# A change to a kernel

A Trainium2 kernel in Tile. Each change is traced through the code before it is run; then its result is given, and at the end why.

## The inputs

From the reference program:

~~~python
D_MODEL = 1024
BATCH = 1
SEQ = 512
DEPTH = 1
N_HEADS = 8
HEAD_DIM = 64
ATTN_WIDTH = N_HEADS * HEAD_DIM
Q_BLOCK = 128
CONV_WIDTH = D_MODEL // 2
CONV_KERNEL = 31
N_EXPERTS = 32
TOP_K = 4
D_EXPERT = D_MODEL
SWIGLU_LIMIT = 7.0
SWIGLU_ALPHA = 1.702
MOE_BLOCK = 128
RMS_EPS = 1e-5
LN_EPS = 1e-5
N_MOD = 6
COL_SIZES = (CONV_WIDTH, CONV_WIDTH,
             ATTN_WIDTH, ATTN_WIDTH, ATTN_WIDTH,
             N_HEADS,
             D_MODEL, D_MODEL)
IN_COLS = sum(COL_SIZES)
kernel_name = "hybrid_conv_fox_moe_block"
_drawn_inputs = setup_inputs
def setup_inputs(seed: int = 0) -> dict:
    key = jax.random.key(seed)
    ks = jax.random.split(key, 24)
    f32 = jnp.float32
    L, D = DEPTH, D_MODEL
    def nrm(k, shape, fan_in, mult=1.0):
        return jax.random.normal(k, shape, f32) * (mult * fan_in ** -0.5)
    return {
        "x": jax.random.normal(ks[0], (BATCH, SEQ, D), f32),
        "c": jax.random.normal(ks[1], (BATCH, D), f32),
        "w_ada": nrm(ks[2], (L, D, N_MOD * D), D, 0.5),
        "b_ada": 0.02 * jax.random.normal(ks[3], (L, N_MOD * D), f32),
        "norm1_g": 1.0 + 0.05 * jax.random.normal(ks[4], (L, D), f32),
        "w_in": nrm(ks[5], (L, D, IN_COLS), D),
        "b_forget": jax.random.uniform(ks[6], (L, N_HEADS), f32, 1.0, 4.0),
        "conv_w": nrm(ks[7], (L, CONV_KERNEL, CONV_WIDTH), CONV_KERNEL),
        "conv_b": 0.02 * jax.random.normal(ks[8], (L, CONV_WIDTH), f32),
        "conv_ln_g": 1.0 + 0.05 * jax.random.normal(ks[9], (L, CONV_WIDTH), f32),
        "conv_ln_b": 0.02 * jax.random.normal(ks[10], (L, CONV_WIDTH), f32),
        "w_conv_out": nrm(ks[11], (L, CONV_WIDTH, D), CONV_WIDTH),
        "w_attn_out": nrm(ks[12], (L, ATTN_WIDTH, D), ATTN_WIDTH),
        "w_out": nrm(ks[13], (L, D, D), D),
        "norm2_g": 1.0 + 0.05 * jax.random.normal(ks[14], (L, D), f32),
        "w_router": nrm(ks[15], (L, D, N_EXPERTS), D),
        "b_router": 0.01 * jax.random.normal(ks[16], (L, N_EXPERTS), f32),
        "w_exp_in": nrm(ks[17], (L, N_EXPERTS, D, 2 * D_EXPERT), D),
        "b_exp_in": 0.02 * jax.random.normal(ks[18], (L, N_EXPERTS, 2 * D_EXPERT), f32),
        "w_exp_out": nrm(ks[19], (L, N_EXPERTS, D_EXPERT, D), D_EXPERT),
        "b_exp_out": 0.02 * jax.random.normal(ks[20], (L, N_EXPERTS, D), f32),
        "final_g": 1.0 + 0.05 * jax.random.normal(ks[21], (D,), f32),
    }
def setup_inputs(seed=0):
    import zlib
    import numpy as np
    out = dict(_drawn_inputs(seed))
    spreads = {}
    factors = {'norm1_g': 4.135,
     'conv_b': 6.753,
     'conv_ln_g': 5.32,
     'conv_ln_b': 23.459,
     'b_router': 14.196,
     'b_exp_in': 8.0,
     'b_exp_out': 24.911,
     'norm2_g': 3.296}
    for name, (base, spread) in spreads.items():
        noise = np.random.default_rng([zlib.crc32(name.encode()), seed]).standard_normal(out[name].shape)
        drawn = base * np.exp(spread * noise) if base else spread * noise
        out[name] = __import__('jax').numpy.asarray(drawn.astype(out[name].dtype))
    for name, factor in factors.items():
        out[name] = (out[name] * factor).astype(out[name].dtype)
    return out
~~~

## The kernel

This version passes the check below. Parts that the changes do not touch are left out, as marked.

~~~python
import math
from contextlib import ExitStack
import concourse.bass as bass
import concourse.tile as tile
from concourse import mybir
from concourse._compat import with_exitstack
F32 = mybir.dt.float32
F32R = mybir.dt.float32r
BF = mybir.dt.bfloat16
I32 = mybir.dt.int32
U32 = mybir.dt.uint32
AF = mybir.ActivationFunctionType
OP = mybir.AluOpType
AX = mybir.AxisListType
PSUM = bass.MemoryType.PSUM
DRAM = bass.MemoryType.DRAM
P = 128
T = 512
D = 1024
NB = T // P
KC = D // P
NH = 8
HD = 64
CW = 512
NTAP = 31
NE = 32
TOPK = 4
FE = 1024
LIMIT = 7.0
ALPHA = 1.702
EPS = 1e-5
FAR = 8192.0
LAST = 2
NW2 = 5
TOP = LIMIT / (1.0 + math.exp(-ALPHA * LIMIT))
@with_exitstack
def hybrid_block(ctx, tc, x, c, w_ada, b_ada, norm1_g, w_in, b_forget, conv_w, conv_b, conv_ln_g,
# ... lines 38 to 40 left out
    MM = nc.tensor.matmul
    TR = nc.tensor.transpose
    ACT = nc.scalar.activation
    TT = nc.vector.tensor_tensor
    TS = nc.vector.tensor_scalar
    STT = nc.vector.scalar_tensor_tensor
# ... lines 47 to 51 left out
    K = ctx.enter_context(tc.tile_pool(name="const", bufs=1))
    W = ctx.enter_context(tc.tile_pool(name="wring", bufs=3))
    G = ctx.enter_context(tc.tile_pool(name="group", bufs=3))
    DR = ctx.enter_context(tc.tile_pool(name="scratch", bufs=1, space=DRAM))
    h2d = DR.tile([T, D], F32, name="h2d")
    x1d = DR.tile([T, D], F32, name="x1d")
    yd = DR.tile([T * TOPK, D], F32, name="yd")
    modd = DR.tile([4, D], F32, name="modd")
    def bc(src, n, parts=P):
        return bass.AP(tensor=src.tensor, offset=src.offset, ap=[[0, parts], [1, n]])
    def f32(ap):
        return ap.bitcast(F32)
    jp = K.tile([P, P], I32, name="jp")
    nc.gpsimd.iota(jp, pattern=[[1, P]], base=0, channel_multiplier=-1)
    ident = K.tile([P, P], F32, name="ident")
    TS(ident, jp, 0.0, None, op0=OP.is_equal)
    identb = K.tile([P, P], BF, name="identb")
    TS(identb, jp, 0.0, None, op0=OP.is_equal)
    strict = K.tile([P, P], BF, name="strict")
    TS(strict, jp, 0.0, None, op0=OP.is_gt)
    onesb = K.tile([P, P], BF, name="onesb")
    nc.vector.memset(onesb, 1.0)
    ones = K.tile([P, P], F32, name="ones")
    nc.vector.memset(ones, 1.0)
    slots = K.tile([P, P], BF, name="slots")
    nc.gpsimd.iota(slots, pattern=[[1, P]], base=1, channel_multiplier=0,
                   allow_small_or_imprecise_dtypes=True)
    eiota = K.tile([P, NE], F32, name="eiota")
    nc.gpsimd.iota(eiota, pattern=[[1, NE]], base=0, channel_multiplier=0,
                   allow_small_or_imprecise_dtypes=True)
    pcol = K.tile([P, 1], F32, name="pcol")
    nc.gpsimd.iota(pcol, pattern=[[0, 1]], base=0, channel_multiplier=1,
                   allow_small_or_imprecise_dtypes=True)
    pcol4 = K.tile([P, 1], F32, name="pcol4")
    TS(pcol4, pcol, 4.0, None, op0=OP.mult)
    info = K.tile([P, NB, NE, 6], BF, name="info")
# ... lines 88 to 90 left out
    kiota = K.tile([P, TOPK], F32, name="kiota")
    nc.gpsimd.iota(kiota, pattern=[[1, TOPK]], base=0, channel_multiplier=0,
                   allow_small_or_imprecise_dtypes=True)
    def rsqrt(dst, src, scale, pool, **kw):
        shape = list(dst.shape)
        v = pool.tile(shape, F32, name="rs_v", **(kw or {"bufs": 1}))
        t = pool.tile(shape, F32, name="rs_t", **(kw or {"bufs": 1}))
        TS(v, src, scale, EPS, op0=OP.mult, op1=OP.add)
        ACT(dst, v, AF.Sqrt)
        nc.vector.reciprocal(dst, dst)
        TT(t, dst, dst, op=OP.mult)
        STT(t, v, -0.5, t, op0=OP.mult, op1=OP.mult)
        STT(dst, t, 1.5, dst, op0=OP.add, op1=OP.mult)
    posb = K.tile([P, NB, NE], BF, name="posb")
    Gd = K.tile([P, NB, NE], F32, name="Gd")
    Mb = K.tile([P, NB, NE], BF, name="Mb")
    posf = K.tile([P, NB, NE], F32, name="posf")
    cnt = K.tile([P, NE], F32, name="cnt")
    v8 = K.tile([P, NB, 8], F32, name="v8")
    i8 = K.tile([P, NB, 8], U32, name="i8")
    tok0 = K.tile([P, 2], I32, name="tok0")
    mosti = K.tile([1, 1], I32, name="mosti")
    slot_tiles = {}
    AD = []
# ... lines 115 to 117 left out
    CG = 2568
    CA = CG + D
    COL = {"uv": 0, "ug": 512, "q": 1024, "k": 1536, "v": 2048, "gc": CG, "ga": CA}
    def raw_slot(dt=F32):
        t = pools[count[0] % len(pools)].tile([P, 2048], dt, name="w", tag="w")
        count[0] += 1
        return t
    def slot(*key):
# ... lines 126 to 128 left out
        if kind == "ada" and key[1]:
            t = AD[0].tile([P, 2048], F32, name="adaw")
        else:
            t = raw_slot()
        if kind in COL:
# ... lines 134 to 136 left out
        elif kind == "ada":
            if key[1] < 2:
                v = t
                nc.sync.dma_start(v, w_ada[key[2] * P:(key[2] + 1) * P, 2048 * key[1]:2048 * (key[1] + 1)])
            else:
                v = t.rearrange("p (c f) -> p c f", c=2)
                nc.sync.dma_start(v, w_ada[2 * key[2] * P:2 * (key[2] + 1) * P, D * (key[1] + 2):D * (key[1] + 3)]
                                  .rearrange("(c p) f -> p c f", p=P))
        elif kind in ("co", "ao"):
            src = (w_conv_out if kind == "co" else w_attn_out).rearrange("(c p) f -> p c f", p=P)
            v = t[:, :1024].rearrange("p (c f) -> p c f", c=4)
            nc.sync.dma_start(v, src[:, :, 256 * key[1]:256 * (key[1] + 1)])
# ... lines 149 to 151 left out
        elif kind == "w1":
            v = t
            nc.sync.dma_start(v, w1[key[1], key[2] * P:(key[2] + 1) * P, :])
        else:
            v = t
            nc.sync.dma_start(t.rearrange("p (c f) -> p c f", c=2),
# ... lines 158 to 160 left out
    def clear(i, zero):
        tc.keep_in_program_order(nc.gpsimd.dma_start(
            yd[256 * i:256 * i + 256].rearrange("(p j) d -> p j d", j=2),
            zero[:, None, :].to_broadcast([P, 2, D])))
    with ExitStack() as fx:
        Fk = fx.enter_context(tc.tile_pool(name="frontc", bufs=1))
        S = fx.enter_context(tc.tile_pool(name="page", bufs=26))
        M = fx.enter_context(tc.tile_pool(name="small", bufs=2))
        AD.append(fx.enter_context(tc.tile_pool(name="adaring", bufs=1)))
        PS = fx.enter_context(tc.tile_pool(name="ps", bufs=8, space=PSUM))
        def bank(name):
            return PS.tile([P, 512], F32, name=name, tag="b")
        def page(shape, dt, name):
            return S.tile(shape, dt, name=name, tag="p")
        def pages(n, shape, dt, name):
            return [page(shape, dt, f"{name}{i}") for i in range(n)]
        vrow = Fk.tile([76, P], F32, name="vrow")
# ... lines 178 to 182 left out
        nc.scalar.dma_start(vrow[72:76], conv_ln_b.rearrange("o (r p) -> (o r) p", p=P))
        cwr = page([NTAP, CW], F32, "cwr")
        nc.scalar.dma_start(cwr, conv_w)
        xt = pages(NB, [P, D], F32, "x")
        wf = Fk.tile([P, KC, 8], F32, name="wf")
        nc.scalar.dma_start(wf, w_in_v[:, :, 2560:2568])
        bfb = Fk.tile([P, 8], F32, name="bfb")
        nc.scalar.dma_start(bfb, bc(b_forget, 8))
        brb = Fk.tile([P, NE], F32, name="brb")
        nc.scalar.dma_start(brb, bc(b_router, NE))
        wr = Fk.tile([P, KC, NE], F32, name="wr")
# ... lines 194 to 196 left out
        vcol = Fk.tile([P, 76], F32, name="vcol")
        nc.vector.tensor_copy(vcol, pv[:, :76])
        cs = K.tile([P, 8], F32, name="cs")
        ACT(cs, vcol[:, 0:8], AF.Sigmoid)
        TT(cs, cs, vcol[:, 0:8], op=OP.mult)
        pw = bank("pw")
        for i in range(4):
            TR(pw[:, 32 * i:32 * i + NTAP], cwr[:, i * P:(i + 1) * P], ident[:NTAP, :NTAP])
        cw = Fk.tile([P, 4, NTAP], F32, name="cw")
        nc.vector.tensor_copy(cw, pw[:, :128].rearrange("p (a b) -> p a b", a=4)[:, :, :NTAP])
        zero = page([P, D], F32, "zero")
        nc.gpsimd.memset(zero, 0.0)
        acc = pages(2, [P, D], F32, "acc")
        def ada_acc(pc, k):
            w = slot("ada", pc, k)
            for i in range(2):
                if pc < 2:
                    wi, o, kk, new = w[:, i * D:(i + 1) * D], acc[i], k, k == 0
                else:
                    wi, o, kk, new = w[:, i, :], acc[0], 2 * k + i, k == 0 and i == 0
                if pc:
                    ACT(o if new else wi, wi, AF.Copy, scale=cs[:, kk:kk + 1])
                    if not new:
                        nc.gpsimd.tensor_tensor(o, o, wi, op=OP.add)
                elif new:
                    TS(o, wi, cs[:, kk:kk + 1], None, op0=OP.mult)
                else:
                    STT(o, wi, cs[:, kk:kk + 1], o, op0=OP.mult, op1=OP.add)
        def ada_cols(pc, dst):
            n = dst.shape[1]
            pa = bank("pa")
            for j in range(n):
                MM(pa[:, j:j + 1], acc[j // 8][:, (j % 8) * P:(j % 8 + 1) * P], ones[:, 0:1], start=(j == 0),
                   stop=(j == n - 1), skip_group_check=True)
            c0 = 16 + (16 * pc if pc < 2 else 16 + 8 * pc)
            TT(dst, pa[:, :n], vcol[:, c0:c0 + n], op=OP.add)
        def hk(t, k):
            return t[k // 2][:, k % 2, :]
        xnT = pages(4, [P, 2, T], F32, "xnT")
# ... lines 236 to 239 left out
        ss = Fk.tile([P, NB], F32, name="ss")
# ... lines 241 to 248 left out
        for k in range(KC):
            pt = bank("pt")
            for b in range(NB):
                TR(pt[:, b * P:(b + 1) * P], xt[b][:, k * P:(k + 1) * P], ident)
            ACT(hk(xnT, k), pt, AF.Copy)
        mod = Fk.tile([P, 16], F32, name="mod")
        ada_cols(0, mod)
        a1 = Fk.tile([P, 8], F32, name="a1")
# ... lines 257 to 260 left out
        for k in range(KC):
            ACT(hk(hh, k), hk(xnT, k), AF.Identity, scale=a1[:, k:k + 1], bias=mod[:, k:k + 1])
            t = M.tile([P, T], F32, name="sg", bufs=6)
            TS(t, hk(xnT, k), a1[:, k:k + 1], mod[:, k:k + 1], op0=OP.mult, op1=OP.add)
            hs_.append(t)
            if k:
                TT(hk(hl, k - 1), hs_[k - 1], f32(hk(hh, k - 1)), op=OP.subtract)
        TT(hk(hl, KC - 1), hs_[KC - 1], f32(hk(hh, KC - 1)), op=OP.subtract)
        order, ready = [], {}
        def split_next():
            if not order:
                return
            key, half = order.pop(0)
            raw = slot(*key)[:, :, half * P:(half + 1) * P]
            kc = raw.shape[1]
            hi = G.tile([P, kc, P], F32R, name="gh", tag="gh")
            lo = G.tile([P, kc, P], F32R, name="gl", tag="gl")
            ACT(hi, raw, AF.Copy)
            TT(lo, raw, f32(hi), op=OP.subtract)
            ready[key, half] = (hi, lo)
        def split_of(key, half):
            while (key, half) not in ready:
                split_next()
            while order and len(ready) < 3:
                split_next()
            return ready.pop((key, half))
        for j in range(4):
            order += [(("uv", j // 2), j % 2), (("ug", j // 2), j % 2)]
        for j in range(4):
            order += [(("q", j // 2), j % 2), (("k", j // 2), j % 2)]
        for n, g in enumerate(("ga", "gc")):
            for j in range(KC):
                order += [((g, j // 2), j % 2), (("co" if n else "ao", j // 2), j % 2)]
        def three(ps, hi, lo, ah, al, kc):
            calls = []
            for k in range(kc):
                calls.append(lambda k=k: MM(ps, hi(k), ah(k), start=(k == 0), stop=False))
                calls.append(lambda k=k: MM(ps, hi(k), al(k), start=False, stop=False))
                calls.append(lambda k=k: MM(ps, lo(k), ah(k), start=False, stop=(k == kc - 1)))
            return calls
        def zgroup(key, half, name):
            hi, lo = split_of(key, half)
            ps = bank(name)
            return ps, three(ps, lambda k: hi[:, k, :], lambda k: lo[:, k, :],
                             lambda k: hk(hh, k), lambda k: hk(hl, k), KC)
        def run(calls):
            for f in calls:
                f()
        apad = pages(2, [P, 2, T + NTAP - 1], F32, "apad")
        for t in apad:
            nc.gpsimd.memset(t[:, :, 0:NTAP - 1], 0.0)
        cacc = pages(2, [P, 2, T], F32, "cacc")
        conv_q = []
        def conv_chunk(j):
            for t in range(NTAP):
                def tap(t=t):
                    src = hk(apad, j)[:, t:t + T]
                    dst = hk(cacc, j)
                    if t == 0:
                        TS(dst, src, cw[:, j, 0:1], vcol[:, 64 + j:65 + j], op0=OP.mult, op1=OP.add)
                    else:
                        STT(dst, src, cw[:, j, t:t + 1], dst, op0=OP.mult, op1=OP.add)
                conv_q.append(tap)
        def taps(n):
            for _ in range(min(n, len(conv_q))):
                conv_q.pop(0)()
        def ada_row(pc):
            n, r = (16, 0) if pc == 1 else (8, pc)
            mc = Fk.tile([P, 16], F32, name="mc")
            ada_cols(pc, mc[:, :n])
            ps = bank("pm")
            TR(ps[:n, :P], mc[:, :n], ident)
            mr = Fk.tile([16, P], F32, name="mr")
            ACT(mr[:n], ps[:n, :P], AF.Copy)
            nc.gpsimd.dma_start(modd[r:r + n // 8].rearrange("r (j p) -> (r j) p", p=P), mr[:n])
        ada_todo = [(1, k) for k in range(KC)] + [(1, -1)] + [(2, k) for k in range(4)] + [(2, -1)]
        ada_todo += [(3, k) for k in range(4)] + [(3, -1)]
        ada_todo = [a for p in zip(ada_todo, [("z", i) for i in range(8)] + [None] * 20) for a in p if a]
        def ada_some(n):
            for _ in range(n):
                if not ada_todo:
                    return
                pc, k = ada_todo.pop(0)
                if pc == "z":
                    clear(k, zero)
                elif k < 0:
                    ada_row(pc)
                else:
                    ada_acc(pc, k)
        def split_v(hf):
            vh = pages(2, [P, 4, 260], F32R, "vh")
            vl = pages(2, [P, 4, 260], F32R, "vl")
            for q4 in range(2):
                ks = slice(4 * q4, 4 * q4 + 4)
                raw = slot("v", hf)[:, ks, :]
                fr = wf[:, ks, 4 * hf:4 * hf + 4]
                ACT(vh[q4][:, :, 256:260], fr, AF.Copy)
                TT(vl[q4][:, :, 256:260], fr, f32(vh[q4][:, :, 256:260]), op=OP.subtract)
                ACT(vh[q4][:, :, 0:256], raw, AF.Copy)
                TT(vl[q4][:, :, 0:256], raw, f32(vh[q4][:, :, 0:256]), op=OP.subtract)
            return vh, vl
        for j in range(4):
            pu, cu = zgroup(("uv", j // 2), j % 2, "pu")
            run(cu)
            taps(5)
            pg, cg = zgroup(("ug", j // 2), j % 2, "pg")
            if j == 3:
                vs = split_v(0)
            run(cg)
            sg = M.tile([P, T], F32, name="sg", bufs=6)
            ACT(sg, pg, AF.Sigmoid)
            TT(hk(apad, j)[:, NTAP - 1:], pu, sg, op=OP.mult)
            conv_chunk(j)
            taps(5 if j < 3 else 1)
            ada_some(2)
        V = pages(2, [P, 2, T], F32, "V")
        fl = Fk.tile([P, NB, 8], F32, name="fl")
        for hf in range(2):
            vh, vl = vs
            if hf == 0:
                vs = split_v(1)
            for b in range(NB):
                ts = slice(b * P, (b + 1) * P)
                ps = bank("pvv")
                for k in range(KC):
                    MM(ps[:, :260], hk(hh, k)[:, ts], vh[k // 4][:, k % 4, :], start=(k == 0), stop=False)
                    MM(ps[:, :260], hk(hh, k)[:, ts], vl[k // 4][:, k % 4, :], start=False, stop=False)
                    MM(ps[:, :260], hk(hl, k)[:, ts], vh[k // 4][:, k % 4, :], start=False, stop=(k == KC - 1))
                ACT(hk(V, b)[:, 256 * hf:256 * hf + 256], ps[:, :256], AF.Copy)
                TT(fl[:, b, 4 * hf:4 * hf + 4], ps[:, 256:260], bfb[:, 4 * hf:4 * hf + 4], op=OP.add)
                taps(3)
                ada_some(1)
        def log_sigmoid(dst, v, n):
            def tmp(name, dt=F32):
                return Fk.tile([P, n], dt, name="ls_" + name)
            a, nf, r, q, i32 = tmp("a"), tmp("n"), tmp("r"), tmp("q"), tmp("i", I32)
            STT(a, v, -1.0, v, op0=OP.mult, op1=OP.max)
            TS(a, a, 87.0, None, op0=OP.min)
            TS(i32, a, 1.4426950408889634, None, op0=OP.mult)
            nc.vector.tensor_copy(nf, i32)
            STT(r, nf, 0.693359375, a, op0=OP.mult, op1=OP.subtract)
            STT(r, nf, -2.12194440054690583e-4, r, op0=OP.mult, op1=OP.add)
            f = 1.0
            cf = []
            for i in range(1, 11):
                f *= i
                cf.append(1.0 / f)
            TS(q, r, cf[9], None, op0=OP.mult)
            for i in range(8, -1, -1):
                STT(q, q, cf[i], r, op0=OP.add, op1=OP.mult)
            TS(nf, nf, -8388608.0, 127 * 8388608.0, op0=OP.mult, op1=OP.add)
            nc.vector.tensor_copy(i32, nf)
            STT(q, q, 1.0, i32.bitcast(F32), op0=OP.add, op1=OP.mult)
            TS(a, q, 2.0, None, op0=OP.add)
            nc.vector.reciprocal(a, a)
            TT(a, a, q, op=OP.mult)
            TT(r, a, a, op=OP.mult)
            TS(q, r, 1.0 / 19, None, op0=OP.mult)
            for i in range(17, 1, -2):
                STT(q, q, 1.0 / i, r, op0=OP.add, op1=OP.mult)
            STT(q, q, 1.0, a, op0=OP.add, op1=OP.mult)
            TS(a, v, 0.0, None, op0=OP.min)
            STT(dst, q, -2.0, a, op0=OP.mult, op1=OP.add)
        tri = Fk.tile([P, P], F32, name="tri")
        TS(tri, jp, 0.0, None, op0=OP.is_ge)
        maskb = Fk.tile([P, P], BF, name="maskb")
        TS(maskb, jp, 0.0, -1e30, op0=OP.is_gt, op1=OP.mult)
        fl2 = fl.rearrange("p b h -> p (b h)")
        log_sigmoid(fl2, fl2, NB * 8)
        def forget_sums():
            pf = bank("pf")
            n = 0
            for b in range(NB):
                for bb in range(b + 1):
                    MM(pf[:, b * 8:b * 8 + 8], tri if bb == b else ones, fl[:, bb, :], start=(n == 0),
                       stop=(n == 9), skip_group_check=True)
                    n += 1
            FH = Fk.tile([P, NB, 8], F32R, name="FH")
            FL = Fk.tile([P, NB, 8], F32R, name="FL")
            pf3 = pf[:, :32].rearrange("p (b h) -> p b h", b=NB)
            nc.vector.tensor_copy(FH, pf3)
            TT(FL, pf3, f32(FH), op=OP.subtract)
            for C, o, sg in ((CQ, 2, 1.0), (CK, 0, -1.0)):
                TS(C[:, :, :, o], f32(FH), sg, None, op0=OP.mult)
                TS(C[:, :, :, o + 1], f32(FL), sg, None, op0=OP.mult)
        def forget_rows():
            pq, pk = bank("pq"), bank("pk")
            for b in range(NB):
                TR(pq[:32, b * P:(b + 1) * P], CQ[:, b].rearrange("p h i -> p (h i)"), ident)
                TR(pk[:32, b * P:(b + 1) * P], CK[:, b].rearrange("p h i -> p (h i)"), ident)
            ACT(FQ, pq[:32, :], AF.Copy)
            ACT(FK, pk[:32, :], AF.Copy)
        CQ = Fk.tile([P, NB, 8, 4], F32, name="CQ")
        CK = Fk.tile([P, NB, 8, 4], F32, name="CK")
        nc.gpsimd.memset(CQ, 1.0)
        nc.gpsimd.memset(CK, 1.0)
        FQ = M.tile([32, T], F32, name="FQ", bufs=1)
        FK = M.tile([32, T], F32R, name="FK", bufs=1)
        hi8 = Fk.tile([32, 8], F32, name="hi8")
        nc.gpsimd.iota(hi8, pattern=[[-4, 8]], base=0, channel_multiplier=1,
                       allow_small_or_imprecise_dtypes=True)
        hm8 = Fk.tile([32, 8], F32, name="hm8")
        TS(hm8, hi8, 0.0, None, op0=OP.is_ge)
        STT(hm8, hi8, 3.0, hm8, op0=OP.is_le, op1=OP.mult)
        scale = HD ** -0.5
        def qk_group(g):
            pq, cq = zgroup(("q", g // 2), g % 2, "zq")
            for f in cq[:-1]:
                f()
                yield
            cq[-1]()
            Q = page([P, 2, T], F32R, "Q")
            rs = [(slice(64 * a, 64 * a + 64), slice(64 - 64 * a, 128 - 64 * a)) for a in range(2)]
            for a, (r, o) in enumerate(rs):
                ACT(Q[r, a, :], pq[r, :], AF.Copy, scale=scale)
            for a, (r, o) in enumerate(rs):
                STT(Q[o, a, :], pq[r, :], scale, f32(Q[r, a, :]), op0=OP.mult, op1=OP.subtract)
            yield
            pk, ck = zgroup(("k", g // 2), g % 2, "zk")
            for f in ck[:-1]:
                f()
                yield
            ck[-1]()
            KH = page([P, 2, T], F32R, "KH")
            KL = page([P, 2, T], F32R, "KL")
            for a, (r, o) in enumerate(rs):
                ACT(KH[r, a, :], pk[r, :], AF.Copy)
            for a, (r, o) in enumerate(rs):
                ACT(KH[o, a, :], pk[r, :], AF.Copy)
                TT(KL[r, a, :], pk[r, :], f32(KH[r, a, :]), op=OP.subtract)
            for a, (r, o) in enumerate(rs):
                ACT(KL[o, a, :], f32(KL[r, a, :]), AF.Copy)
            qks[g] = (Q, KH, KL)
            yield
        qks = {}
        atH, atL = [], []
        for _ in qk_group(0):
            pass
        taps(5)
        forget_sums()
        qk1 = qk_group(1)
        for _ in range(24):
            next(qk1)
        forget_rows()
        taps(5)
        units = [(h, qb) for h in range(NH) for qb in range(NB)]
        fq, pt_t, st, po = {}, {}, {}, {}
        def score(h, qb):
            g, a = divmod(h, 2)
            Q, KH, KL = qks[g]
            if qb == 2 and h + 1 < NH or (h, qb) == (0, 0):
                h1 = h + 1 if qb else 0
                t = M.tile([32, T], F32R, name="fqh")
                ACT(t, FQ, AF.Copy, scale=hm8[:, h1:h1 + 1])
                fq[h1] = t
            n = (qb + 1) * P
            nn = max(n, 256)
            qs = slice(qb * P, qb * P + P)
            ps = bank("sc")
            MM(ps[:, :nn], Q[:, a, qs], KH[:, a, :nn], start=True, stop=False)
            MM(ps[:, :nn], Q[:, a, qs], KL[:, a, :nn], start=False, stop=False)
            MM(ps[:, :nn], fq[h][:, qs], FK[:, :nn], start=False, stop=False)
            MM(ps[:, qb * P:n], identb, maskb, start=False, stop=True)
            sm = M.tile([P, 2], F32, name="sm", bufs=8)
            nc.vector.tensor_reduce(sm[:, 0:1], ps[:, :n], axis=AX.X, op=OP.max, negate=True)
            pr = M.tile([P, T], F32, name="pr", tag="sg", bufs=6)
            ACT(pr[:, :n], ps[:, :n], AF.Exp, bias=sm[:, 0:1], accum_out=sm[:, 1:2])
            st[h, qb] = (pr, sm)
        def weigh(h, qb):
            pr, sm = st[h, qb]
            n = (qb + 1) * P
            nc.vector.reciprocal(sm[:, 1:2], sm[:, 1:2])
            ACT(pr[:, :n], pr[:, :n], AF.Copy, scale=sm[:, 1:2])
        def turn(h, qb):
            if qb == 0:
                pt_t[h] = pages(2, [P, 2, T], F32, "PT")
            pr, _ = st.pop((h, qb))
            ps = bank("tp")
            for kb in range(qb + 1):
                TR(ps[:, kb * P:(kb + 1) * P], pr[:, kb * P:(kb + 1) * P], ident)
            for i in range((qb + 2) // 2):
                k0, k1 = 2 * i, min(2 * i + 2, qb + 1)
                dst = pt_t[h][i][:, 0:k1 - k0, qb * P:(qb + 1) * P]
                src = ps[:, k0 * P:k1 * P].rearrange("p (k q) -> p k q", k=k1 - k0)
                if qb == 3 and i:
                    nc.vector.tensor_copy(dst, src)
                else:
                    ACT(dst, src, AF.Copy)
        def value(h):
            g, a = divmod(h, 2)
            if a == 0:
                po[g] = bank("po")
            for kb in range(NB):
                MM(po[g][64 * a:64 * a + 64, kb * P:], hk(V, kb)[:, HD * h:HD * h + HD],
                   hk(pt_t[h], kb)[:, kb * P:], start=(kb == 0), stop=(kb == NB - 1))
            if a == 1:
                if g % 2 == 0:
                    atH.append(page([P, 2, T], F32R, "atH"))
                    atL.append(page([P, 2, T], F32R, "atL"))
                ACT(hk(atH, g), po[g], AF.Copy)
                TT(hk(atL, g), po[g], f32(hk(atH, g)), op=OP.subtract)
        gate_ps = {}
        def gate_calls(i, key):
            ps, calls = zgroup((key, i // 2), i % 2, "zg")
            gate_ps[key, i] = ps
            for f in calls:
                f()
                yield
        def fillers():
            yield from qk1
            for g in range(2, 4):
                yield from qk_group(g)
            yield from gate_calls(0, "ga")
        fill = fillers()
        LAG = 4
        pend = []
        for i, (h, qb) in enumerate(units):
            while h // 2 not in qks:
                next(fill)
            score(h, qb)
            for _ in range(6):
                next(fill, None)
            if i:
                weigh(*units[i - 1])
            if i >= LAG:
                hh_, qq = units[i - LAG]
                turn(hh_, qq)
                if qq == NB - 1:
                    pend.append((i + 2, hh_))
            while pend and pend[0][0] <= i:
                value(pend.pop(0)[1])
            taps(2 if i % 2 else 1)
            if i % 4 == 2:
                ada_some(1)
        for _ in fill:
            pass
        weigh(*units[-1])
        mH, mL, ag = [], [], []
        def oproj(i, which, ah, al):
            hi, lo = split_of((which, i // 2), i % 2)
            ps = bank("po")
            run(three(ps, lambda k: hi[:, k, :], lambda k: lo[:, k, :],
                      lambda k: hk(ah, k), lambda k: hk(al, k), 4))
            return ps
        def gate(i, key):
            if (key, i) not in gate_ps:
                for _ in gate_calls(i, key):
                    pass
            g = M.tile([P, T], F32, name="sg", bufs=6)
            ACT(g, gate_ps.pop((key, i)), AF.Sigmoid)
            return g
        for _ in gate_calls(1, "ga"):
            pass
        for i in range(len(units) - LAG, len(units)):
            turn(*units[i])
        while pend:
            value(pend.pop(0)[1])
        for _ in gate_calls(2, "ga"):
            pass
        value(NH - 1)
        def ao_step(i):
            g = gate(i, "ga")
            ps = oproj(i, "ao", atH, atL)
            if i % 2 == 0:
                ag.append(page([P, 2, T], F32, "ag"))
            TT(hk(ag, i), g, ps, op=OP.mult)
        for i in range(3):
            ao_step(i)
            taps(8)
        taps(1000)
        ao_step(3)
        ada_some(1)
        pmu = bank("pmu")
        for j in range(4):
            MM(pmu, ones, hk(cacc, j), start=(j == 0), stop=(j == 3))
        nmu = M.tile([P, T], F32, name="nmu", bufs=1)
        ACT(nmu, pmu, AF.Copy, scale=1.0 / CW)
        sqs = []
        for j in range(4):
            TT(hk(cacc, j), hk(cacc, j), nmu, op=OP.subtract)
            sq = M.tile([P, T], F32, name="sg", bufs=6)
            ACT(sq, hk(cacc, j), AF.Square)
            sqs.append(sq)
        ao_step(4)
        ada_some(1)
        pvr = bank("pvr")
        for j in range(4):
            MM(pvr, ones, sqs[j], start=(j == 0), stop=(j == 3))
        rstd = M.tile([P, T], F32, name="nmu", bufs=1)
        rsqrt(rstd, pvr, 1.0 / CW, M, tag="sg", bufs=6)
        ao_step(5)
        aH = pages(2, [P, 2, T], F32R, "aH")
        aL = pages(2, [P, 2, T], F32R, "aL")
        def ln_out(j):
            a = hk(cacc, j)
            TT(a, a, rstd, op=OP.mult)
            TS(a, a, vcol[:, 68 + j:69 + j], vcol[:, 72 + j:73 + j], op0=OP.mult, op1=OP.add)
            sg = M.tile([P, T], F32, name="sg", bufs=6)
            ACT(sg, a, AF.Sigmoid)
            TT(a, a, sg, op=OP.mult)
            ACT(hk(aH, j), a, AF.Copy)
            TT(hk(aL, j), a, f32(hk(aH, j)), op=OP.subtract)
        ln_out(0)
        ln_out(1)
        ao_step(6)
        ln_out(2)
        ln_out(3)
        ao_step(7)
        for i in range(KC):
            g = gate(i, "gc")
            ps = oproj(i, "co", aH, aL)
            TT(g, g, ps, op=OP.mult)
            TT(g, g, hk(ag, i), op=OP.add)
            if i % 2 == 0:
                mH.append(page([P, 2, T], F32R, "mH"))
                mL.append(page([P, 2, T], F32R, "mL"))
            ACT(hk(mH, i), g, AF.Copy)
            TT(hk(mL, i), g, f32(hk(mH, i)), op=OP.subtract)
            ada_some(1)
        g1 = [M.tile([P, T], F32, name="g1", tag="fqh") for _ in range(2)]
        sh2 = page([P, D], F32, "sh2")
# ... lines 682 to 696 left out
        ss2 = Fk.tile([P, NB, 2], F32, name="ss2")
        xgs = [G.tile([P, D], F32, name="xg0", tag="gh"), G.tile([P, D], F32, name="xg1", tag="gl")]
# ... lines 699 to 701 left out
        def load_x(b):
            xrs[b] = G.tile([P, D], F32, name="xr", tag="gh")
            nc.gpsimd.dma_start(xrs[b], x2d[b * P:(b + 1) * P, :])
        def out_part(b, hf, ks):
            bs = slice(b * P, (b + 1) * P)
            hs = slice(hf * 512, hf * 512 + 512)
            if (b, hf) not in pbs:
                pbs[b, hf] = bank("pb")
            ps = pbs[b, hf]
            for k in ks:
                mh, ml = hk(mH, k)[:, bs], hk(mL, k)[:, bs]
                MM(ps, mh, woH[k][:, hs], start=(k == 0), stop=False)
                MM(ps, mh, woL[k][:, hs], start=False, stop=False)
                MM(ps, ml, woH[k][:, hs], start=False, stop=(k == KC - 1))
        def resid(b, hf):
            hs = slice(hf * 512, hf * 512 + 512)
            if hf == 0:
                h2s[b] = G.tile([P, D], F32, name="h2", tag="gl")
            t, xr = h2s[b][:, hs], xrs[b][:, hs]
            TT(t, pbs[b, hf], g1[hf], op=OP.mult)
            TT(xr, xr, t, op=OP.add)
            ACT(t, xr, AF.Square, accum_out=ss2[:, b, hf:hf + 1])
        def norm(b):
            bs = slice(b * P, (b + 1) * P)
            s2, h2, xr = ss2[:, b, 0:1], h2s[b], xrs[b]
            TT(s2, s2, ss2[:, b, 1:2], op=OP.add)
            rsqrt(s2, s2, 1.0 / D, Fk)
            for hf in range(2):
                hs = slice(hf * 512, hf * 512 + 512)
                STT(h2[:, hs], xr[:, hs], s2, A2[:, hs], op0=OP.mult, op1=OP.mult)
                TT(h2[:, hs], h2[:, hs], sh2[:, hs], op=OP.add)
            nc.gpsimd.dma_start(h2d[bs, :], h2)
            nc.gpsimd.dma_start(x1d[bs, :], xr)
        def logits(b):
            h2, h2T = h2s[b], []
            for hf in range(2):
# ... lines 738 to 741 left out
                h2T.append(M.tile([P, T], F32, name="h2T", tag="sg", bufs=6))
# ... lines 743 to 748 left out
        E4 = Fk.tile([P, NB, TOPK, NE], BF, name="E4")
        oh01 = Fk.tile([P, NB, 2, P], BF, name="oh01")
        def choose(b, pl):
            lg = M.tile([P, NE], F32, name="lg")
            TT(lg, pl[:, :NE], brb, op=OP.add)
            nc.vector.max(v8[:, b, :], lg)
            nc.vector.max_index(i8[:, b, :], v8[:, b, :], lg)
            TT(E4[:, b], eiota[:, None, :].to_broadcast([P, TOPK, NE]),
               i8[:, b, :TOPK, None].to_broadcast([P, TOPK, NE]), op=OP.is_equal)
            with nc.allow_low_precision("zeros and ones"):
                nc.vector.tensor_reduce(Mb[:, b, :], E4[:, b].rearrange("p k e -> p e k"), axis=AX.X, op=OP.add)
        def places(b):
            pr = prs[b] = bank("prk")
            for bb in range(b + 1):
                MM(pr[:, :NE], strict if bb == b else onesb, Mb[:, bb, :], start=(bb == 0), stop=(bb == b))
            STT(posb[:, b, :], pr[:, :NE], 1.0, Mb[:, b, :], op0=OP.add, op1=OP.mult)
            TT(oh01[:, b], slots[:, None, :].to_broadcast([P, 2, P]),
               posb[:, b, 0:2, None].to_broadcast([P, 2, P]), op=OP.is_equal)
            if b < NB - 1:
                STT(posf[:, b, :], pr[:, :NE], 1.0, Mb[:, b, :], op0=OP.add, op1=OP.mult)
# ... lines 769 to 794 left out
        def gather(e, idx):
            nc.gpsimd.indirect_dma_start(
                out=xgs[e % 2], out_offset=None, in_=h2d[:, :],
                in_offset=bass.IndirectOffsetOnAxis(ap=idx, axis=0),
                bounds_check=T - 1, oob_is_err=False)
# ... lines 800 to 802 left out
        nm = Fk.tile([P, NB], F32, name="nm")
        sm4 = Fk.tile([P, NB], F32, name="sm4")
        g4 = Fk.tile([P, NB, TOPK], F32, name="g4")
# ... lines 806 to 810 left out
        for b in range(NB):
            E2 = M.tile([P, TOPK, NE], F32, name="E2")
            TT(E2, E4[:, b], g4[:, b, :, None].to_broadcast([P, TOPK, NE]), op=OP.mult)
            nc.vector.tensor_reduce(Gd[:, b, :], E2.rearrange("p k e -> p e k"), axis=AX.X, op=OP.add)
            E3 = M.tile([P, TOPK, NE], F32, name="E3")
# ... lines 816 to 818 left out
        r = Fk.tile([P, NB, NE], F32, name="r")
# ... lines 820 to 829 left out
    with ExitStack() as ex:
        RW = dict(reuse_waits="tile")
        X = ex.enter_context(tc.tile_pool(name="xp", bufs=2, **RW))
        H = ex.enter_context(tc.tile_pool(name="hilo", bufs=4, **RW))
        W2 = ex.enter_context(tc.tile_pool(name="wring2", bufs=NW2, **RW))
        PT = ex.enter_context(tc.tile_pool(name="pst", bufs=2, space=PSUM, **RW))
        PH = ex.enter_context(tc.tile_pool(name="psh", bufs=1, space=PSUM, **RW))
        pools[:] = [W] * 3 + [W2] * NW2
        count[0] = 0
        dstx = X.tile([P, NE], I32, name="dstx", bufs=1)
        gat = X.tile([P, NE], F32, name="gat", bufs=1)
        tokf = X.tile([P, NE], F32, name="tokf", bufs=1)
        tokx = X.tile([P, NE], I32, name="tokx", bufs=1)
        ohs, pis = {}, {}
        def slot_oh(e):
            ohs[e] = X.tile([P, NB, P], BF, name="oh")
            TT(ohs[e], slots[:, None, :].to_broadcast([P, NB, P]),
               posb[:, :, e:e + 1].to_broadcast([P, NB, P]), op=OP.is_equal)
        def slot_mm(e):
            pis[e] = PT.tile([P, 512], F32, name="pi", tag="t")
            for b in range(NB):
                MM(pis[e][:, :6], ohs[e][:, b, :], info[:, b, e, :], start=(b == 0), stop=(b == NB - 1))
        def slot_out(e):
            si = X.tile([P, 6], F32, name="si")
            nc.vector.tensor_copy(si, pis[e][:, :6])
            ds = X.tile([P, 1], F32, name="ds")
            es = slice(e, e + 1)
            TT(ds, si[:, 0:1], si[:, 1:2], op=OP.add)
            TS(tokx[:, es], ds, 0.25, FAR / 4, op0=OP.mult, op1=OP.add)
            if e >= NE - LAST:
                TS(tokf[:, es], ds, 0.25, FAR / 4, op0=OP.mult, op1=OP.add)
            STT(dstx[:, es], ds, FAR, si[:, 2:3], op0=OP.add, op1=OP.add)
            STT(gat[:, es], si[:, 3:4], si[:, 4:5], si[:, 5:6], op0=OP.add, op1=OP.add)
        g2b = X.tile([P, D], F32, name="g2b", bufs=1)
        XT = {}
        def turn_x(e):
            hi = G.tile([P, KC, P], F32R, name="xh", tag="gh")
            lo = G.tile([P, KC, P], F32R, name="xl", tag="gl")
            for hf in range(2):
                ps = PT.tile([P, 512], F32, name="px", tag="t")
# ... lines 870 to 877 left out
        HT, HM, PSH, PSY = {}, {}, {}, {}
        def swiglu(e):
            ph = PSH[e]
            u = X.tile([P, FE], F32, name="sg_u", bufs=1)
            s = X.tile([P, FE], F32, name="sg_s", bufs=1)
            HM[e] = u
            def first():
                ACT(s, ph[:, :FE], AF.Sigmoid, scale=ALPHA)
                ACT(u, ph[:, FE:], AF.Identity, bias=1.0)
            return [first,
                    lambda: STT(s, ph[:, :FE], LIMIT, s, op0=OP.min, op1=OP.mult),
                    lambda: TS(u, u, LIMIT + 1.0, 1.0 - LIMIT, op0=OP.min, op1=OP.max),
                    lambda: STT(u, s, TOP, u, op0=OP.min, op1=OP.mult)]
        def turn_h(e):
            hi = X.tile([P, KC, P], F32R, name="hmh", bufs=1)
            lo = X.tile([P, KC, P], F32R, name="hml", bufs=1)
            for hf in range(2):
                ps = PT.tile([P, 512], F32, name="pz", tag="t")
# ... lines 896 to 903 left out
        def finish(e):
            y = X.tile([P, D], F32, name="y")
            STT(y, PSY[e], gat[:, e:e + 1], g2b, op0=OP.mult, op1=OP.mult)
            nc.gpsimd.indirect_dma_start(
                out=yd[:, :], out_offset=bass.IndirectOffsetOnAxis(ap=dstx[:, e:e + 1], axis=0),
                in_=y, in_offset=None, bounds_check=T * TOPK - 1, oob_is_err=False)
# ... lines 910 to 916 left out
        def split(key):
            raw = slot(*key)
            hi = H.tile([P, 2048], F32R, name="wh", tag="wh")
            lo = H.tile([P, 2048], F32R, name="wl", tag="wl")
            ACT(hi, raw, AF.Copy)
            TT(lo, raw, f32(hi), op=OP.subtract)
            parts[key] = (hi, lo)
        def mm_w1(e, k):
            if k == 0:
                PSH[e] = PH.tile([P, 2 * FE], F32, name="ph")
# ... lines 927 to 936 left out
        def mm_w2(e, k):
            if k == 0:
                PSY[e] = PH.tile([P, D], F32, name="py")
# ... lines 940 to 950 left out
        def end_loads():
# ... lines 952 to 959 left out
            for b in range(NB):
                x2s.append(G.tile([P, D], F32, name="x2", tag=("gh", "gl")[b % 2]))
# ... lines 962 to 966 left out
        def bias_rows():
# ... lines 968 to 973 left out
            pgt = PT.tile([P, 512], F32, name="pgt", tag="t")
# ... lines 975 to 981 left out
        def place(e, t):
            places_of[e] = t
            TS(t, end["tio"], tokf[:, e:e + 1], None, op0=OP.is_equal)
        def weighted(e):
            t = raw_slot(F32R)
            hi, lo = yhl[e] = t[:, 0:D], t[:, D:2 * D]
            raw = X.tile([P, D], F32, name="y")
            for hf in range(2):
                hs = slice(hf * 512, hf * 512 + 512)
                STT(raw[:, hs], PSY[e][:, hs], gat[:, e:e + 1], g2b[:, hs], op0=OP.mult, op1=OP.mult)
                ACT(hi[:, hs], raw[:, hs], AF.Copy)
                TT(lo[:, hs], raw[:, hs], f32(hi[:, hs]), op=OP.subtract)
# ... lines 994 to 996 left out
        b1s = X.tile([64, 2 * FE], F32R, name="b1s", bufs=1)
        b1r = [X.tile([64, FE], F32, name="y") for n in range(2)]
# ... lines 999 to 1007 left out
        sel = X.tile([64, NE], F32R, name="sel", bufs=1)
        self_ = X.tile([64, NE], F32, name="self", bufs=1)
        TT(self_, ident[:64, 0:32], ident[:64, 32:64], op=OP.add)
        nc.vector.tensor_copy(sel, self_)
        ssq = X.tile([P, NB], F32, name="ssq", bufs=1)
        rs_ = X.tile([P, NB], F32, name="rsx", bufs=1)
        later = []
        for i, (kind, e, k) in enumerate(steps):
# ... lines 1016 to 1019 left out
            if kind == "w1":
# ... lines 1021 to 1046 left out
                if k == 4 and e + 1 < NE:
                    turn_x(e + 1)
                if e + 2 < NE and (k == 4 if e else k == 7):
                    gather(e + 2, tokx[:, e + 2:e + 3])
                if k == KC - 1:
                    later = swiglu(e)
                    later.pop(0)()
                    if e in (0, NE - 1):
                        while later:
                            later.pop(0)()
            else:
                if e == NE - 1 and k == 0:
                    weighted(NE - 2)
# ... lines 1060 to 1066 left out
        pz = PH.tile([P, 2 * FE], F32, name="ph")
        pz = [pz[:, 512 * n:512 * n + 512] for n in range(4)]
        def combine(n, es, first):
            b, hf = divmod(n, 2)
            bs, hs = slice(b * P, (b + 1) * P), slice(hf * 512, hf * 512 + 512)
            if first:
                MM(pz[n], end["gt"][:, bs], end["B2"][:, hs], start=True, stop=False)
            for e in es:
                for j, part in enumerate(yhl[e]):
                    MM(pz[n], places_of[e][:, bs], part[:, hs], start=False, stop=(e == NE - 1 and j == 1))
        weighted(NE - 1)
        pz += [PT.tile([P, 512], F32, name="pz", tag="t") for _ in range(2)]
        py = PH.tile([P, D], F32, name="py")
# ... lines 1080 to 1083 left out
        def joined(b):
            for hf in range(2):
                hs = slice(hf * 512, hf * 512 + 512)
                TT(x2s[b][:, hs], pz[2 * b + hf], x2s[b][:, hs], op=OP.add)
            ACT(outs[b // 2][:, b % 2, :], x2s[b], AF.Square, accum_out=ssq[:, b:b + 1])
        def leave(b):
            rsqrt(rs_[:, b:b + 1], ssq[:, b:b + 1], 1.0 / D, X, bufs=2)
            o = outs[b // 2][:, b % 2, :]
            STT(o, x2s[b], rs_[:, b:b + 1], end["fg"], op0=OP.mult, op1=OP.mult)
            nc.sync.dma_start(out2d[b * P:(b + 1) * P, :], o)
# ... lines 1094 to 1098 left out
    def more_block(e, blk, tab, O, OW, PO):
        de = bass.ds(e, 1)
        ti = O.tile([P, NB, 7], F32, name="ti")
        nc.sync.dma_start(ti, tab[de].rearrange("o p b i -> p (o b) i"))
        tb = O.tile([P, NB, 6], BF, name="tb")
        nc.vector.tensor_copy(tb, ti[:, :, 0:6])
        pos = O.tile([P, NB], F32, name="pos")
        TS(pos, ti[:, :, 6], -float(P * blk), None, op0=OP.add)
        oh = O.tile([P, NB, P], BF, name="oh")
        TT(oh, slots[:, None, :].to_broadcast([P, NB, P]), pos[:, :, None].to_broadcast([P, NB, P]),
           op=OP.is_equal)
        pi = PO.tile([P, 512], F32, name="pi", tag="t", bufs=2)
        for b in range(NB):
            MM(pi[:, :6], oh[:, b, :], tb[:, b, :], start=(b == 0), stop=(b == NB - 1))
        si = O.tile([P, 6], F32, name="si")
        nc.vector.tensor_copy(si, pi[:, :6])
        ds = O.tile([P, 1], F32, name="ds")
        tok = O.tile([P, 1], I32, name="tok")
        dst = O.tile([P, 1], I32, name="dst")
        gt = O.tile([P, 1], F32, name="gt")
# ... lines 1119 to 1122 left out
        xg = O.tile([P, D], F32, name="xg")
# ... lines 1124 to 1127 left out
        def turned(src, name):
            hi = O.tile([P, KC, P], F32R, name=name + "h")
            lo = O.tile([P, KC, P], F32R, name=name + "l")
            for hf in range(2):
                ps = PO.tile([P, 512], F32, name="pt", tag="t", bufs=2)
# ... lines 1133 to 1140 left out
        def product(ps, src, xs, n, more):
            for k in range(KC):
                raw = OW.tile([P, 2 * FE], F32, name="raw")[:, :n]
                hi = OW.tile([P, 2 * FE], F32R, name="hi")[:, :n]
                lo = OW.tile([P, 2 * FE], F32R, name="lo")[:, :n]
                nc.sync.dma_start(raw, src(k))
                ACT(hi, raw, AF.Copy)
                TT(lo, raw, f32(hi), op=OP.subtract)
                for j, (l, r) in enumerate(((xs[0], hi), (xs[0], lo), (xs[1], hi))):
                    for o in range(0, n, 512):
                        MM(ps[:, o:o + 512], l[:, k, :], r[:, o:o + 512], start=(k == 0 and j == 0),
                           stop=(not more and k == KC - 1 and j == 2))
        ph = PO.tile([P, 2 * FE], F32, name="ph")
        product(ph, lambda k: w1[de, k * P:(k + 1) * P, :].rearrange("o p f -> p (o f)"), turned(xg, "x"),
                2 * FE, True)
        b1e = O.tile([1, 2 * FE], F32, name="b1e")
# ... lines 1157 to 1159 left out
        g = O.tile([P, FE], F32, name="g")
        u = O.tile([P, FE], F32, name="u")
        s = O.tile([P, FE], F32, name="s")
        TS(g, ph[:, :FE], LIMIT, None, op0=OP.min)
        ACT(s, g, AF.Sigmoid, scale=ALPHA)
        TS(u, ph[:, FE:], LIMIT, -LIMIT, op0=OP.min, op1=OP.max)
        STT(u, u, 1.0, g, op0=OP.add, op1=OP.mult)
        TT(u, u, s, op=OP.mult)
        py = PO.tile([P, D], F32, name="py")
        product(py, lambda k: w2[de, k * P:(k + 1) * P, :].rearrange("o p f -> p (o f)"), turned(u, "h"),
                D, False)
        y = O.tile([P, D], F32, name="y")
        ACT(y, py, AF.Copy, scale=gt)
# ... lines 1173 to 1177 left out
    with tc.If(most > P):
        with ExitStack() as ox:
            O = ox.enter_context(tc.tile_pool(name="clear", bufs=1))
            zero = O.tile([P, D], F32, name="zero")
# ... lines 1182 to 1184 left out
        with ExitStack() as ox:
            O = ox.enter_context(tc.tile_pool(name="more", bufs=1))
            OW = ox.enter_context(tc.tile_pool(name="more_w", bufs=2))
            OP_ = ox.enter_context(tc.tile_pool(name="more_ps", bufs=1, space=PSUM))
            OD = ox.enter_context(tc.tile_pool(name="more_d", bufs=1, space=DRAM))
            tab = OD.tile([NE, P, NB, 7], F32, name="tab")
            cntd = OD.tile([NE, 1], I32, name="cntd")
            big = O.tile([P, NE, NB, 7], F32, name="big")
# ... lines 1193 to 1195 left out
            cnti = O.tile([1, NE], I32, name="cnti")
            nc.vector.tensor_copy(cnti, cnt[0:1, :])
            nc.sync.dma_start(cntd.rearrange("e o -> o e"), cnti)
            with tc.For_i(0, NE, 1) as e:
                ce = O.tile([1, 1], I32, name="ce")
# ... lines 1201 to 1206 left out
        with ExitStack() as ox:
            E_ = ox.enter_context(tc.tile_pool(name="end", bufs=2))
            fgb = E_.tile([P, D], F32, name="fgb", bufs=1)
            nc.sync.dma_start(fgb, bc(final_g, D))
            g2b = E_.tile([P, D], F32, name="g2b", bufs=1)
            nc.sync.dma_start(g2b, modd[3:4, :].to_broadcast([P, D]))
            ydv = yd.rearrange("(t k) d -> t k d", k=TOPK)
            for b in range(NB):
                bs = slice(b * P, (b + 1) * P)
                yt = E_.tile([P, TOPK, D], F32, name="yt")
# ... lines 1217 to 1220 left out
                x2 = E_.tile([P, D], F32, name="x2")
                TT(x2, x2s[b], yt[:, 0, :], op=OP.add)
                s = E_.tile([P, 1], F32, name="se")
# ... lines 1224 to 1227 left out
_INS = ['x', 'c', 'w_ada', 'b_ada', 'norm1_g', 'w_in', 'b_forget', 'conv_w', 'conv_b', 'conv_ln_g',
        'conv_ln_b', 'w_conv_out', 'w_attn_out', 'w_out', 'norm2_g', 'w_router', 'b_router', 'w_exp_in',
        'b_exp_in', 'w_exp_out', 'b_exp_out', 'final_g']
_OUTS = [((1, T, D), 'float32')]
def kernel(**inputs):
# ... lines 1233 to 1239 left out
    for name in _INS:
        a = _np.ascontiguousarray(inputs[name])
        arrays[f"in_{name}_dram"] = a
        args.append(nc.dram_tensor(f"in_{name}_dram", a.shape, _mybir.dt.from_np(a.dtype), kind="ExternalInput").ap())
    for i, (shape, dtype) in enumerate(_OUTS):
        dt = _mybir.dt.from_np(_np.dtype(dtype))
        args.append(nc.dram_tensor(f"out_{i}_dram", shape, dt, kind="ExternalOutput").ap())
# ... lines 1247 to 1252 left out
~~~

## The check

Each version is built for the chip and then run in the instruction-level simulator with its race detector on. The run must end, and the outputs must be finite and agree with the reference within bounds. A version can fail by a data race, a semaphore race, a deadlock, NaN or inf, wrong values, a read of memory that it has not written, or a refusal by the build. The simulator fills memory that was never written with NaN and refuses most reads of bytes that still belong to an earlier tile. Tile gives a tile its slot at its first write; tiles of one tag take their slots in the order in which the code first writes them, while other ready work may be reordered; a deadlock over slots is found when the kernel is built. The race detector takes semaphore waits and drains, with what follows from them, as order. Queue order serves between TensorE's matmuls and transposes, except in the row-tile case below; on another engine it does not order a compute instruction's write after an earlier compute instruction's read, whatever the distance. It also counts as data races, when nothing orders them, two engines on one PSUM bank and 32-partition quadrant, reads included; two matmuls from different row tiles of one tiling mode into one bank and quadrant; and two Pool instructions in which different Q7 cores both read or both write the same 16 partitions, the cores being counted from each operand's start partition. A wait on an engine's compute instruction covers its earlier compute instructions. Most reads of SBUF or PSUM bytes last written under another tensor's name are refused, padding included.

## Change 1, to the kernel above

~~~diff
--- before.py
+++ after.py
@@ -359,26 +359,11 @@
                 ACT(vh[q4][:, :, 0:256], raw, AF.Copy)
                 TT(vl[q4][:, :, 0:256], raw, f32(vh[q4][:, :, 0:256]), op=OP.subtract)
             return vh, vl
-        for j in range(4):
-            pu, cu = zgroup(("uv", j // 2), j % 2, "pu")
-            run(cu)
-            taps(5)
-            pg, cg = zgroup(("ug", j // 2), j % 2, "pg")
-            if j == 3:
-                vs = split_v(0)
-            run(cg)
-            sg = M.tile([P, T], F32, name="sg", bufs=6)
-            ACT(sg, pg, AF.Sigmoid)
-            TT(hk(apad, j)[:, NTAP - 1:], pu, sg, op=OP.mult)
-            conv_chunk(j)
-            taps(5 if j < 3 else 1)
-            ada_some(2)
         V = pages(2, [P, 2, T], F32, "V")
         fl = Fk.tile([P, NB, 8], F32, name="fl")
+        vs = [split_v(0), split_v(1)]
         for hf in range(2):
-            vh, vl = vs
-            if hf == 0:
-                vs = split_v(1)
+            vh, vl = vs[hf]
             for b in range(NB):
                 ts = slice(b * P, (b + 1) * P)
                 ps = bank("pvv")
@@ -388,8 +373,6 @@
                     MM(ps[:, :260], hk(hl, k)[:, ts], vh[k // 4][:, k % 4, :], start=False, stop=(k == KC - 1))
                 ACT(hk(V, b)[:, 256 * hf:256 * hf + 256], ps[:, :256], AF.Copy)
                 TT(fl[:, b, 4 * hf:4 * hf + 4], ps[:, 256:260], bfb[:, 4 * hf:4 * hf + 4], op=OP.add)
-                taps(3)
-                ada_some(1)
         def log_sigmoid(dst, v, n):
             def tmp(name, dt=F32):
                 return Fk.tile([P, n], dt, name="ls_" + name)
@@ -427,6 +410,18 @@
         TS(maskb, jp, 0.0, -1e30, op0=OP.is_gt, op1=OP.mult)
         fl2 = fl.rearrange("p b h -> p (b h)")
         log_sigmoid(fl2, fl2, NB * 8)
+        for j in range(4):
+            pu, cu = zgroup(("uv", j // 2), j % 2, "pu")
+            run(cu)
+            taps(5)
+            pg, cg = zgroup(("ug", j // 2), j % 2, "pg")
+            run(cg)
+            sg = M.tile([P, T], F32, name="sg", bufs=6)
+            ACT(sg, pg, AF.Sigmoid)
+            TT(hk(apad, j)[:, NTAP - 1:], pu, sg, op=OP.mult)
+            conv_chunk(j)
+            taps(5 if j < 3 else 1)
+            ada_some(2)
         def forget_sums():
             pf = bank("pf")
             n = 0
~~~

### Trace

1. The hunks in order.
 - Hunk 1 removes the u/gate/conv loop (banks "pu"/"pg", `apad`, `conv_q`, `ada_some(2)`) from before the V projection. `split_v(0)` and `split_v(1)` now both run up front (8 pages of tag "p", ring `w`), and `vs` becomes a list.
 - Hunk 2 drops `taps(3)` and `ada_some(1)` from the V loop, which has 2 × 4 trips.
 - Hunk 3 reinserts the loop after `log_sigmoid`, without its `split_v(0)`.

2. Do the pages still fit? Tag "p" has 26 slots. Visible pages before V are cwr 1, x 4, zero 1, acc 2 and xnT 4. `hh`/`hl` come from partly hidden lines and look like 4 + 4, and apad adds 2, giving 22. `split_v(0)` reaches 26. `split_v(1)` needs four more; cwr was last read by its transposes and xt by transposes before the splits. Then V takes 2 and cacc takes 2. Lasting tiles are zero 1, acc 2, hh/hl 8, apad 2, cacc 2, V 2 and splits 8 = 25, within 26. The cacc pages are now first written after V, when the split pages can also be freed. No cycle appears.

3. Do the weight rings stall? `slot("v", 0)` and `slot("v", 1)` are read only by `split_v`, whose copies do not depend on later slots. After them come uv0, ug0 and so on. In `split_of`, `while order and len(ready) < 3` runs before the pop, so at most three gh/gl pairs are held. The next prefetch follows `run(cu)` or `run(cg)` of the popped pair. At j=0 the pairs are uv0/0, ug0/0, uv0/1; at j=3 the prefetch reaches q0 and k0. The cache lines of `slot` are left out, but the printed demand closes this.

4. Are data written before use? V reads `hh`, `hl`, `vh` and `vl`, all produced earlier. `fl` is complete for both halves (columns 0:4 and 4:8, b 0..3) before `log_sigmoid`. `vs[hf]` selects the matching pair. V matmuls accumulate with start at k=0 and stop at k=7 on the `hl` product, in one bank each.

5. Do conv taps survive? 4 × 31 = 124 taps are queued. Twenty-four calls' worth in the V loop disappear, yet `taps(1000)` before `pmu` drains the rest, in order. cacc is complete.

6. Is the ada work still drained? `ada_todo` is 8 + 1 + 4 + 1 = 14 entries, then 4 + 1 more = 19. Zipping with 8 "z" entries gives 27. Items 1..16 alternate (1,k) and z; 17 is (1,-1); 18..21 are (2,0..3); 22 is (2,-1); 23..26 are (3,0..3); 27 is (3,-1).

7. Pops before the change: 4 × 2 = 8 in the j loop, 8 in the V loop, 8 in the unit loop (`i % 4 == 2` for i = 2, 6, ..., 30), 1 after `ao_step(3)`, 1 after `ao_step(4)`, 8 in the "gc" loop. That is 34, seven above 27.

8. Pops after: 8 + 0 + 8 + 1 + 1 + 8 = 26. The last "gc" trip i=7 pops item 26, `ada_acc(3, 3)`. Item 27, `ada_row(3)`, stays in the list, and no printed line pops it.

9. What does item 27 write? For pc=3, `n, r = (8, 3)`, so `modd[3:4]` is written from `mr[:8]`. pc=1 writes rows 0 and 1, pc=2 row 2. No other printed line writes `modd`. Row 3 is gate two: the tail path loads `g2b` from `modd[3:4, :]`, and `finish` and `weighted` multiply each expert result by their `g2b`, whose load is in unprinted lines. Lines 682 to 696 are left out, so a further drain there cannot be excluded; none is printed.

10. Consequences elsewhere: rows 0 to 2 are written by pops 17 and 22, before `g1`, `sh2` and `A2`. All eight `clear` calls run by pop 16, so `yd` is zeroed. The front stage should be sound.

11. Weighing: pages, rings, taps and V close. The one fault is a count, independent of schedule: 26 pops for 27 items leaves row 3 of DRAM `modd` unwritten, and the `g2b` load then takes never-written bytes, which hold NaN. The unwritten read comes before any NaN reaches the output. The forecast is failure by that read, with the hidden lines as the doubt.

Verdict before the run: it reads memory that it has not written, or goes out of bounds (chance of passing: 14 in 100).

### Result

The version produced NaN or inf.

~~~text
NonfiniteError: modd_69 has 131072 nan elements, 100%
~~~

## Trying a fix

Step 8 found it: 26 pops for 27 items. `modd_69` is the DRAM tile `modd`; 131072 = 128 × 1024 is one row broadcast to `[P, D]`, consistent with unwritten row 3 loaded as `g2b`, likely in left-out lines. Removing the V loop's `ada_some(1)` set it off.

~~~diff
--- before.py
+++ after.py
@@ -374,4 +374,5 @@
                 ACT(hk(V, b)[:, 256 * hf:256 * hf + 256], ps[:, :256], AF.Copy)
                 TT(fl[:, b, 4 * hf:4 * hf + 4], ps[:, 256:260], bfb[:, 4 * hf:4 * hf + 4], op=OP.add)
+                ada_some(1)
         def log_sigmoid(dst, v, n):
             def tmp(name, dt=F32):
~~~

Eight pops return, so 34 calls again serve 27 items, and item 27, `ada_row(3)`, runs at the first "gc" trip. Sixteen items are again popped before the unit loop, so `acc` and `zero` are held no longer than in the passing kernel. The conv loop stays after `log_sigmoid`. The remaining risk is the new mix of `adaw` loads with the V projection, or a fault hidden behind the NaN; neither shows in the printed lines. Chance of passing: 90 in 100.

The patched version passed the check.

The pass confirms that the missing pop was the fault and that no second one lay behind the NaN in the patched order, in which `adaw` loads are again mixed with the V projection; the patched version was not run on a chip. The patch cures the fault. It gives up one part of the change, a V loop free of ada work, and keeps the moved conv loop. `ada_some(2)` in the "gc" loop would also give 34 pops. That `g2b` is loaded in left-out lines stays a likely reading.

## Why change 1 failed

The rule comes from the code: `ada_some(n)` takes at most n entries of `ada_todo`, and no printed line drains the remainder. Before the change, a surplus of seven pops protected the last entry, `(3, -1)`; removing eight used it up.

A chip would be harmed as well (not run). The row would hold whatever lay in that DRAM, and `finish` and `weighted` multiply every expert result by `g2b`. The NaN fill belongs to the simulator.

The trace in hindsight. The forecast was right about the failure and the missing write, but its class was not: step 11 and the verdict expected a failure by the read of unwritten memory, and the check filed the run as NaN or inf. Steps 8 and 9 decided it, and both hold. The check reports NaN in `modd` itself, not in an output.

The result settles the doubt of step 9: no unprinted line, among them those before `ss2`, did the missing work. The `hh`/`hl` page count in step 2 and the ring argument in step 3 rested on left-out lines. The failing version built, so no slot deadlock was found, and the patched version passed with the same page and ring order in the moved loops.

To carry over. When a change removes or moves calls that each do one item of a queued work list, count the items against all remaining calls, and trace what the last item writes to its readers.
